# A change to a kernel

A Trainium2 kernel in Tile. Each change is traced through the code before it is run; then its result is given, and at the end why.

## The inputs

From the reference program:

~~~python
D_MODEL = 1024
BATCH = 1
SEQ = 256
DEPTH = 2
EPS = 1e-6
HEAD_DIM = 64
ATTN_Q_HEADS = 8
ATTN_KV_HEADS = 2
ATTN_GROUP = ATTN_Q_HEADS // ATTN_KV_HEADS
ATTN_WIDTH = ATTN_Q_HEADS * HEAD_DIM
KV_WIDTH = ATTN_KV_HEADS * HEAD_DIM
WINDOW = 128
ATTN_BLOCK = WINDOW
ROPE_THETA = 10000.0
SSM_HEADS = 8
SSM_HEAD_DIM = 64
SSM_WIDTH = SSM_HEADS * SSM_HEAD_DIM
SSM_GROUPS = 2
SSM_HEADS_PER_GROUP = SSM_HEADS // SSM_GROUPS
SSM_STATE = 128
CONV_WIDTH = 4
CONV_CH = SSM_WIDTH + 2 * SSM_GROUPS * SSM_STATE
CHUNK = 128
MIX_WIDTH = ATTN_WIDTH + SSM_WIDTH
IN_WIDTH = ATTN_WIDTH + 2 * KV_WIDTH + SSM_WIDTH + CONV_CH + SSM_HEADS
IN_SPLITS = [ATTN_WIDTH,
             ATTN_WIDTH + KV_WIDTH,
             ATTN_WIDTH + 2 * KV_WIDTH,
             ATTN_WIDTH + 2 * KV_WIDTH + SSM_WIDTH,
             ATTN_WIDTH + 2 * KV_WIDTH + SSM_WIDTH + CONV_CH]
FFN_DIM = 2816
N_EXPERTS = 8
TOP_K = 2
EXPERT_DIM = 3584
MOE_BLOCK = 256
N_DENSE = (DEPTH + 1) // 2
~~~

The reference program's inputs, by name, type and shape:

~~~text
x: float32 [1, 256, 1024]
c: float32 [1, 1024]
positions: int32 [1, 256]
ada_w: float32 [2, 1024, 6144]
ada_b: float32 [2, 6144]
norm_mix_g: float32 [2, 1024]
norm_ffn_g: float32 [2, 1024]
w_in: float32 [2, 1024, 2312]
w_out: float32 [2, 1024, 1024]
attn_sinks: float32 [2, 8]
conv_w: float32 [2, 4, 1024]
conv_b: float32 [2, 1024]
dt_bias: float32 [2, 8]
a_log: float32 [2, 8]
d_skip: float32 [2, 8]
ssm_norm_g: float32 [2, 512]
ffn_w_gate: float32 [1, 1024, 2816]
ffn_w_up: float32 [1, 1024, 2816]
ffn_w_down: float32 [1, 2816, 1024]
router_w: float32 [1, 1024, 8]
moe_w_gate: float32 [1, 8, 1024, 3584]
moe_w_up: float32 [1, 8, 1024, 3584]
moe_w_down: float32 [1, 8, 3584, 1024]
final_norm_g: float32 [1024]
~~~

## The kernel

This version passes the check below. Parts that the changes do not touch are left out, as marked.

~~~python
import numpy as np
from contextlib import ExitStack
import concourse.bass as bass
import concourse.tile as tile
from concourse import mybir
F32 = mybir.dt.float32
F32R = mybir.dt.float32r
I32 = mybir.dt.int32
U32 = mybir.dt.uint32
AF = mybir.ActivationFunctionType
OP = mybir.AluOpType
AX = mybir.AxisListType
P = 128
D = 1024
KT = D // P
T = 256
# ... lines 17 to 19 left out
FFN = 2816
# ... lines 21 to 29 left out
def two_pi_parts():
    left = 2.0 * np.pi
    parts = []
    for bits in (9, 11, 11):
# ... lines 34 to 36 left out
        parts.append(float(v))
        left -= v
    parts.append(float(np.float32(left)))
# ... lines 40 to 47 left out
    def hi(self, k, a=0, b=None):
# ... lines 49 to 51 left out
class Stream:
# ... lines 53 to 57 left out
        self.tiles = {}
# ... lines 59 to 70 left out
            t = self.raw_pool.tile([P, RAW], F32, name="raw")
# ... lines 72 to 76 left out
                self.nc.sync.dma_start(dst, src)
            self.tiles[self.loaded] = t
            self.loaded += 1
    def _split(self):
        if self.split_unit is None:
            j = self.split_to
            while j < len(self.units) and self.units[j]["kind"] != "w":
                j += 1
            if j >= self.loaded:
                return False
            self.split_unit, self.split_half = j, 0
            self.parts[j] = []
        nc, j = self.nc, self.split_unit
        u, t = self.units[j], self.tiles[j]
        h = u["n"] // 2
        a = h * self.split_half
        hi = self.split_pool.tile([P, RAW // 2], F32R, name="hi")
        lo = self.split_pool.tile([P, RAW // 2], F32R, name="lo")
        nc.scalar.activation(hi[:, :h], t[:, a:a + h], AF.Copy)
        nc.vector.tensor_tensor(lo[:, :h], t[:, a:a + h], hi[:, :h].bitcast(F32), op=OP.subtract)
        self.parts[j].append((hi, lo))
        self.split_half += 1
        self.split_count += 1
        if self.split_half == 2:
            self.split_unit, self.split_to = None, j + 1
            self.release(j)
        return True
    def prime(self, n=LOOK):
        while self.split_count < self.used_count + n and self._split():
            pass
    def take_cols(self, tag):
        parts = self.take(tag, 2).parts
        return [[[parts[n][i][:, k * 512:(k + 1) * 512] for i in range(2)] for k in range(2)] for n in range(2)]
    def take(self, tag, nk):
        j = self.next
        u = self.units[j]
        assert u["kind"] == "w" and u["tag"] == tag, (u["tag"], tag)
        self.next += 1
        while j not in self.parts or len(self.parts[j]) < 2:
            assert self._split()
        return Weight(self.parts.pop(j), nk, u["n"] // nk)
    def used(self):
        self.used_count += 1
        self.prime()
    def take_raw(self, tag):
        j = self.next
        u = self.units[j]
        assert u["kind"] == "raw" and u["tag"] == tag, (u["tag"], tag)
        self.next += 1
        return j, self.tiles[j]
    def release(self, j):
        self.done[j] = True
        self.pump()
def trunk(ctx, tc, x, c, positions, ada_w, ada_b, norm_mix_g, norm_ffn_g, w_in, w_out, attn_sinks,
          conv_w, conv_b, dt_bias, a_log, d_skip, ssm_norm_g, ffn_w_gate, ffn_w_up, ffn_w_down,
          router_w, moe_w_gate, moe_w_up, moe_w_down, final_norm_g, inv_freq, out, dbg=None):
    nc = tc.nc
    V, A, G, PE = nc.vector, nc.scalar, nc.gpsimd, nc.tensor
    const = ctx.enter_context(tc.tile_pool(name="const", bufs=1))
    raw_pool = ctx.enter_context(tc.tile_pool(name="raws", bufs=RAW_BUFS))
    split_pool = ctx.enter_context(tc.tile_pool(name="splits", bufs=SPLIT_BUFS))
    act = ctx.enter_context(tc.tile_pool(name="act", bufs=1))
    psum = ctx.enter_context(tc.tile_pool(name="psum", bufs=1, space=bass.MemoryType.PSUM))
    def ps(tag):
        return psum.tile([P, 512], F32, name="ps_" + tag, tag=tag, bufs={"w": 3, "m": 3, "d": 1, "a": 1}[tag])
    def bcast_rows(src, n, off=0):
        return bass.AP(tensor=src.tensor, offset=src.offset + off, ap=[[0, P], [1, n]])
    units = []
    def add_w(tag, loads, n):
        units.append(dict(kind="w", tag=tag, loads=loads, n=n))
    def add_cols(tag, w2d, c0, width):
        for kh in range(2):
            src = w2d[kh * 512:(kh + 1) * 512, c0:c0 + width].rearrange("(k p) f -> p k f", p=P)
            add_w(tag, [(0, 4 * width, src)], 4 * width)
    def add_rows(tag, w2d, r0, nrow):
        src = w2d[r0:r0 + nrow * P, :].rearrange("(k p) f -> p k f", p=P)
        add_w(tag, [(0, nrow * D, src)], nrow * D)
# ... lines 154 to 160 stand in the diff
            if width == 256:
                src = w_in[l, :, c0:c0 + width].rearrange("(k p) f -> p k f", p=P)
                out_.append(lambda s=src, t=tag: add_w((t, l), [(0, 8 * 256, s)], 8 * 256))
            else:
                for kh in range(2):
                    src = w_in[l, kh * 512:(kh + 1) * 512, c0:c0 + width].rearrange("(k p) f -> p k f", p=P)
                    out_.append(lambda s=src, t=tag, w=width: add_w((t, l), [(0, 4 * w, s)], 4 * w))
        return out_
    FCH = [(i * 512, min(512, FFN - i * 512)) for i in range((FFN + 511) // 512)]
    def ffn_units():
        out_ = []
        for ci, (c0, w) in enumerate(FCH):
            for half in range(0, w, 256):
                for wt, tag in ((ffn_w_gate[0], "g"), (ffn_w_up[0], "u")):
                    src = wt[:, c0 + half:c0 + half + 256].rearrange("(k p) f -> p k f", p=P)
                    out_.append(lambda s=src, t=tag: add_w((t, "ffn"), [(0, 2048, s)], 2048))
                src = ffn_w_down[0, c0 + half:c0 + half + 256, :].rearrange("(k p) f -> p k f", p=P)
                out_.append(lambda s=src: add_w(("d", "ffn"), [(0, 2048, s)], 2048))
        return out_
# ... lines 180 to 186 stand in the diff
    for k in range(KT):
        add_ada(0, 0, k)
    for f in win_units(0):
        f()
    for k in range(KT):
        add_ada(0, 1, k)
    for k2 in range(4):
        add_ada_half(0, 0, k2)
    wo_units(0)
    for k2 in range(4):
        add_ada_half(0, 1, k2)
    n_ffn = 3 * FFN // 256
    n_late = 3 * KT
    ada_at = [(i + 1) * n_late // n_ffn - i * n_late // n_ffn for i in range(n_ffn)]
    n = 0
    for i, f in enumerate(ffn_units()):
        f()
        for _ in range(ada_at[i]):
            add_ada(1, n // KT, n % KT)
            n += 1
    for f in win_units(1):
        f()
    wo_units(1)
    def add_down(e, ch):
        for hf in range(2):
            r0 = ch * 512 + hf * 256
            if (e, ch, hf) == (NE - 1, 6, 1):
                src = moe_w_down[0, e, r0:r0 + 256, :].rearrange("(k p) f -> p k f", p=P)
                add_w(("d", e), [(n * D, (n + 1) * D, src[:, :, n * 512:(n + 1) * 512]) for n in range(2)], 2048)
            else:
                add_rows(("d", e), moe_w_down[0, e], r0, 2)
    pend_d = None
    for e in range(NE):
        for ch in range(7):
            for wt, tag in ((moe_w_gate, "g"), (moe_w_up, "u")):
                add_cols((tag, e), wt[0, e], ch * 512, 512)
            if pend_d is not None:
                add_down(*pend_d)
            pend_d = (e, ch)
    add_down(*pend_d)
    S = Stream(nc, raw_pool, split_pool, units)
    xtok = act.tile([P, 2, D], F32, name="xtok", tag="A8")
    for b in range(2):
        nc.sync.dma_start(xtok[:, b, :], x[0, b * P:(b + 1) * P, :])
    rows1 = act.tile([P, P], F32, name="rows1", tag="sq", bufs=3)
    rows2 = act.tile([P, P], F32, name="rows2", tag="sq", bufs=3)
    o = 0
    col = {}
    for nm, t, n in (("nmg", norm_mix_g, 16), ("nfg", norm_ffn_g, 16), ("ng", ssm_norm_g, 8),
                     ("cb", conv_b, 16), ("cw", conv_w, 64), ("fg", final_norm_g, 8)):
        src = bass.AP(tensor=t.tensor, offset=t.offset, ap=[[P, n], [1, P]])
        nc.scalar.dma_start(rows1[o:o + n, :], src)
        col[nm] = o
        o += n
    nc.scalar.dma_start(rows2[0:8, :], bass.AP(tensor=c.tensor, offset=c.offset, ap=[[P, 8], [1, P]]))
    nc.scalar.dma_start(rows2[8:104, :], bass.AP(tensor=ada_b.tensor, offset=ada_b.offset, ap=[[P, 96], [1, P]]))
    S.pump()
    small = const.tile([P, 4, DEPTH * 8], F32)
    for i, t in enumerate((attn_sinks, dt_bias, a_log, d_skip)):
        nc.scalar.dma_start(small[:, i, :], bcast_rows(t, DEPTH * 8))
    sink_bc, dtb_bc, alog_bc, dsk_bc = (small[:, i, :] for i in range(4))
    pos_i = const.tile([P, 2], I32)
    nc.scalar.dma_start(pos_i, bass.AP(tensor=positions.tensor, offset=positions.offset, ap=[[1, P], [P, 2]]))
    ifr = const.tile([P, 32], F32)
    nc.scalar.dma_start(ifr, bcast_rows(inv_freq, 32))
    rw = const.tile([P, KT, NE], F32)
    nc.scalar.dma_start(rw, router_w[0].rearrange("(k p) e -> p k e", p=P))
    jp = const.tile([P, P], F32)
    G.iota(jp, pattern=[[1, P]], base=0, channel_multiplier=-1, allow_small_or_imprecise_dtypes=True)
    iota_t = const.tile([P, T], F32)
    G.iota(iota_t, pattern=[[1, T]], base=0, channel_multiplier=0, allow_small_or_imprecise_dtypes=True)
    ident = const.tile([P, P], F32)
    V.tensor_scalar(ident, jp, 0.0, None, op0=OP.is_equal)
    tri = const.tile([P, P], F32)
    V.tensor_scalar(tri, jp, 0.0, None, op0=OP.is_ge)
    before = const.tile([P, P], F32)
    V.tensor_scalar(before, jp, 0.0, None, op0=OP.is_gt)
# ... lines 264 to 287 left out
    V.tensor_scalar(half, half, 0.5, None, op0=OP.mult)
# ... lines 289 to 295 left out
    cth = act.tile([P, KT], F32, name="cth", tag="amp", bufs=2)
    A.activation(cth, ct, AF.Tanh)
    V.scalar_tensor_tensor(ct, cth, 1.0, ct, op0=OP.add, op1=OP.mult)
# ... lines 299 to 345 left out
    def ada_late(l, g, k):
        j, t = S.take_raw(("ada", l, g, k))
        if k == 0:
            ada_acc[g] = act.tile([P, 2048], F32, name="adacc", tag=("A8", "B8", "xbc")[g])
# ... lines 350 to 358 left out
    def ada_out(l, g, p):
        r = act.tile([P, 512], F32, name="adar", tag="adar")
        A.activation(r, p, AF.Copy)
# ... lines 362 to 367 left out
    def ada_half(l, part, k2):
# ... lines 369 to 379 left out
        if k2 == 3:
            r = act.tile([P, 512], F32, name="adar", tag="adar")
            A.activation(r, p, AF.Copy)
# ... lines 383 to 409 left out
    class Norm:
        def __init__(self):
            self.p = None
        def add(self, k):
            if self.p is None:
                self.p = ps("m")
            sq = act.tile([P, T], F32, name="sq", tag="sq", bufs=3)
            A.activation(sq, xT[:, k, :], AF.Square)
            i = k % 4
            PE.matmul(self.p[32 * i:32 * i + 32, 0:T], ones[:, 0:32], sq, start=(k < 4), stop=(k >= 4))
        def rstd(self):
            part = act.tile([P, T], F32, name="npart", tag="kT")
            A.activation(part, self.p[:, 0:T], AF.Copy)
# ... lines 423 to 432 left out
    def make_amp(l, which):
        amp = act.tile([P, KT], F32, name="amp", tag="amp", bufs=2)
# ... lines 435 to 437 left out
    def modulate(norm, l, which, amp):
        r = norm.rstd_bc()
        hi = act.tile([P, KT, T], F32R, name="act_hi", tag="act_hi")
        lo = act.tile([P, KT, T], F32R, name="act_lo", tag="act_lo")
        sh = mod(l, 3 * which)
        for k in range(KT):
            t = act.tile([P, T], F32, name="nt", tag="sq", bufs=3)
            V.scalar_tensor_tensor(t, xT[:, k, :], amp[:, k:k + 1], r, op0=OP.mult, op1=OP.mult)
            A.activation(hi[:, k, :], t, AF.Identity, bias=sh[:, k:k + 1])
            V.scalar_tensor_tensor(lo[:, k, :], t, sh[:, k:k + 1], hi[:, k, :].bitcast(F32), op0=OP.add, op1=OP.subtract)
        return hi, lo
    def mm3(o_, s_hi, s_lo, m_hi, m_lo, start, stop):
        PE.matmul(o_, s_hi, m_hi, start=start, stop=False, skip_group_check=True)
        PE.matmul(o_, s_hi, m_lo, start=False, stop=False, skip_group_check=True)
        PE.matmul(o_, s_lo, m_hi, start=False, stop=stop, skip_group_check=True)
    chains = []
    def spawn(gen):
        chains.append([gen, 0])
    def tick(n=1):
        for _ in range(n):
            for ch in list(chains):
                if ch[1] > 0:
                    ch[1] -= 1
                    continue
                try:
                    w_ = next(ch[0])
                    ch[1] = (w_ or 1) - 1
                except StopIteration:
                    chains.remove(ch)
    def drain():
        while chains:
            tick()
    def feat_tile(l, h, tag, width, extra):
        hi, lo = h
        b0, b1 = ps("w"), ps("w")
        bx = ps("m") if extra else None
        for kh in range(2):
            w = S.take((tag, l), 4)
            for hf in range(2):
                if extra:
                    for k in (2 * hf, 2 * hf + 1):
                        kk_ = kh * 4 + k
                        mm3(bx[0:8, 0:T], w.hi(k, 512, 520), w.lo(k, 512, 520), hi[:, kk_, :], lo[:, kk_, :],
                            kk_ == 0, kk_ == KT - 1)
                for i in range(4):
                    b = (b0, b1)[i // 2][:, (i % 2) * T:(i % 2 + 1) * T]
                    for k in (2 * hf, 2 * hf + 1):
                        kk_ = kh * 4 + k
                        mm3(b, w.hi(k, i * P, (i + 1) * P), w.lo(k, i * P, (i + 1) * P), hi[:, kk_, :], lo[:, kk_, :],
                            kk_ == 0 and i % 2 == 0, kk_ == KT - 1)
                    if i == 1:
                        tick()
                S.used()
                tick()
        return b0, b1, bx
    def tok_tile(l, h, tag, width):
        hi, lo = h
        bs = [ps("w"), ps("w")]
        nk = 2048 // width
        for kh in range(KT // nk):
            w = S.take((tag, l), nk)
            for hf in range(2):
                for b in range(2):
                    for k in range(hf * nk // 2, (hf + 1) * nk // 2):
                        kk_ = kh * nk + k
                        mm3(bs[b][:, 0:width], hi[:, kk_, b * P:(b + 1) * P], lo[:, kk_, b * P:(b + 1) * P],
                            w.hi(k), w.lo(k), kk_ == 0, kk_ == KT - 1)
                    if b == 0:
                        tick()
                S.used()
                tick()
        return bs
    def hv(t):
        return t.rearrange("p (h d) -> p h d", h=8)
    def per_head(t):
        return t[:, :, None].to_broadcast([P, 8, 64])
    def mixer(l, h):
        xbc = act.tile([P, 8, T], F32, name="xbc", tag="xbc")
        zy = act.tile([P, 2, 2, 512], F32, name="zy", tag="B8")
# ... lines 517 to 533 stand in the diff
        gs = act.tile([P, 2, 2], F32, name="gs", tag="gs")
        hp = act.tile([P, 512], F32, name="hp", tag="hp")
        dt = dv[:, 5, :]
        def rope(src, nh, b, dst):
            n = nh * 64
            m1 = act.tile([P, 512], F32, name="rm1", tag="rm", bufs=2)
            m2 = act.tile([P, 512], F32, name="rm2", tag="rm", bufs=2)
            sv = src.rearrange("p (h d) -> p h d", d=64)
            m1v = m1[:, 0:n].rearrange("p (h d) -> p h d", d=64)
            m2v = m2[:, 0:n].rearrange("p (h d) -> p h d", d=64)
            V.tensor_tensor(m1v, sv, cs2[:, 0, b, :][:, None, :].to_broadcast([P, nh, 64]), op=OP.mult)
            for a_, b_ in ((0, 32), (32, 0)):
                sn = cs2[:, 1, b, a_:a_ + 32][:, None, :].to_broadcast([P, nh, 32])
                V.tensor_tensor(m2v[:, :, a_:a_ + 32], sv[:, :, b_:b_ + 32], sn, op=OP.mult)
            if nh == 8:
                dv_, a_, b_ = (t.rearrange(f, g=2, d=64) for t, f in ((dst, "p (i g d) -> p g i d"),
                                                                     (m1[:, 0:n], "p (g i d) -> p g i d"),
                                                                     (m2[:, 0:n], "p (g i d) -> p g i d")))
                V.tensor_tensor(dv_, a_, b_, op=OP.add)
            else:
                V.tensor_tensor(dst, m1[:, 0:n], m2[:, 0:n], op=OP.add)
        units_a = ((1, 0, 0), (1, 0, 1), (0, 0, 0), (1, 1, 0), (1, 1, 1), (0, 1, 0))
        def k_chain(bs):
            for b in range(2):
                rope(bs[b][:, 0:P], 2, b, kr[:, b, :])
                A.activation(vtok[:, b, :], bs[b][:, P:2 * P], AF.Copy)
            yield 1
            p = ps("m")
            for b in range(2):
                PE.transpose(p[:, b * P:(b + 1) * P], kr[:, b, :], ident)
            yield 1
            late["kT"] = act.tile([P, T], F32, name="kT", tag="kT")
            A.activation(late["kT"], p[:, 0:T], AF.Copy)
            ready.add("k")
        def attn_unit(n, g, hf):
            kT = late["kT"]
            nk = T if n else P
            nh = 2 if n else 4
            sm = act.tile([P, 512], F32, name="sm", tag="sm", bufs=4)
            smv = sm.rearrange("p (a b) -> p a b", a=nh)
            bk = ps("m")
            bkv = bk.rearrange("p (a b) -> p a b", a=nh)
            PE.matmul(bk, identb, (amask2 if n else amask4).rearrange("p a b -> p (a b)"), start=True, stop=False,
                      skip_group_check=True)
            for j in range(nh):
                i = hf * 2 + j if n else j
                PE.matmul(bkv[:, j, :], qT[g * 64:(g + 1) * 64, i, n * P:(n + 1) * P], kT[g * 64:(g + 1) * 64, 0:nk],
                          start=False, stop=True, skip_group_check=True)
            yield 1
            st = act.tile([P, 4, 4], F32, name="st", tag="st", bufs=3)
            mx, es, rs, rd = (st[:, i_, 0:nh] for i_ in range(4))
            h0 = l * 8 + g * 4 + (hf * 2 if n else 0)
            skv = sink_bc[:, h0:h0 + nh]
            V.tensor_reduce(mx, bkv, axis=AX.X, op=OP.max)
            V.scalar_tensor_tensor(mx, mx, 0.125, skv, op0=OP.mult, op1=OP.max)
            V.tensor_tensor(es, skv, mx, op=OP.subtract)
            V.tensor_scalar(mx, mx, -1.0, None, op0=OP.mult)
            yield 1
            A.activation(es, es, AF.Exp)
            for j in range(nh):
                A.activation(smv[:, j, :], bkv[:, j, :], AF.Exp, bias=mx[:, j:j + 1], scale=0.125, accum_out=rs[:, j:j + 1])
            yield 1
            V.tensor_tensor(rs, rs, es, op=OP.add)
# ... lines 597 to 603 stand in the diff
                for j in range(nh):
                    o_ = (kb * nh + j) * P
                    PE.transpose(p_[:, o_:o_ + P], smv[:, j, kb * P:(kb + 1) * P], ident)
            yield 1
            pt = act.tile([P, nb, nh, P], F32, name="pt", tag="pt", bufs=2)
            A.activation(pt.rearrange("p a b t -> p (a b t)"), p_, AF.Copy)
            yield 1
            av = ps("m")
            for j in range(nh):
                o_ = av[64 * (j % 2):64 * (j % 2) + 64, (j // 2) * P:(j // 2 + 1) * P]
# ... lines 614 to 621 stand in the diff
            qrs = {}
            for b in (1, 0):
# ... lines 624 to 630 stand in the diff
                    PE.transpose(p[:, i * P:(i + 1) * P], qrs[b][:, i * P:(i + 1) * P], ident)
# ... lines 632 to 648 stand in the diff
                src = (b0, b1)[i // 2][:, (i % 2) * T:(i % 2 + 1) * T]
                ci = base + i
                cw = [vt[:, col["cw"] + (l * 4 + j) * 8 + ci:][:, 0:1] for j in range(4)]
                cb = vt[:, col["cb"] + l * 8 + ci:][:, 0:1]
                acc = xbc[:, ci, :]
                A.activation(acc, src, AF.Identity, scale=cw[3], bias=cb)
                for s_ in (1, 2, 3):
                    V.scalar_tensor_tensor(acc[:, s_:], src[:, :T - s_], cw[3 - s_], acc[:, s_:], op0=OP.mult, op1=OP.add)
                yield 1
            for i in range(base, base + 4, 2):
                th = act.tile([P, 512], F32, name="th", tag="rm", bufs=2)
                xv = xbc[:, i:i + 2, :].rearrange("p i t -> p (i t)")
                A.activation(th, xv, AF.Tanh)
                V.scalar_tensor_tensor(xv, th, 1.0, xv, op0=OP.add, op1=OP.mult)
        mts = {}
        mixed = []
        ready = set()
        def wait_for(*keys):
            while not all(k in ready for k in keys):
                yield 1
        def bc_chain(b0, b1, bx):
            v_, e_, u_, s_, q_, _ = (dv[:, i, :] for i in range(6))
            A.activation(dtr, bx[0:8, 0:T], AF.Copy)
            yield 1
            dt_ps = ps("m")
            for b in range(2):
                PE.transpose(dt_ps[:, b * 8:(b + 1) * 8], dtr[:, b * P:(b + 1) * P], ident[0:8, 0:8])
            yield 1
            V.tensor_tensor(v_.rearrange("p (b h) -> p b h", b=2), dt_ps[:, 0:16].rearrange("p (b h) -> p b h", b=2),
                            dtb_bc[:, hcols][:, None, :].to_broadcast([P, 2, 8]), op=OP.add)
            V.scalar_tensor_tensor(u_, v_, -1.0, v_, op0=OP.mult, op1=OP.min)
            A.activation(e_, u_, AF.Exp)
            yield from conv(b0, b1, 4)
            V.tensor_scalar(u_, e_, 2.0, None, op0=OP.add)
            V.reciprocal(u_, u_)
            V.tensor_tensor(s_, e_, u_, op=OP.mult)
            V.tensor_tensor(u_, s_, s_, op=OP.mult)
            V.tensor_scalar(q_, u_, 1.0 / 17, None, op0=OP.mult)
            yield 1
            for dd in (15, 13, 11, 9):
                V.scalar_tensor_tensor(q_, q_, 1.0 / dd, u_, op0=OP.add, op1=OP.mult)
            yield 1
            for dd in (7, 5, 3):
                V.scalar_tensor_tensor(q_, q_, 1.0 / dd, u_, op0=OP.add, op1=OP.mult)
            V.scalar_tensor_tensor(q_, q_, 1.0, s_, op0=OP.add, op1=OP.mult)
            V.tensor_scalar(v_, v_, 0.0, None, op0=OP.max)
            V.scalar_tensor_tensor(dt, q_, 2.0, v_, op0=OP.mult, op1=OP.add)
            V.tensor_tensor(dta.rearrange("p (b h) -> p b h", b=2), dt.rearrange("p (b h) -> p b h", b=2),
                            aneg[:, hcols][:, None, :].to_broadcast([P, 2, 8]), op=OP.mult)
            ready.add("dt")
            yield 1
            cb_ps = ps("m")
            for ch in range(2):
                for g in range(2):
                    i = ch * 2 + g
                    PE.matmul(cb_ps[:, i * P:(i + 1) * P], xbc[:, 4 + g, ch * P:(ch + 1) * P],
                              xbc[:, 6 + g, ch * P:(ch + 1) * P], start=True, stop=True)
            yield 1
            A.activation(cbm.rearrange("p i t -> p (i t)"), cb_ps, AF.Copy)
            ac_ps = ps("m")
            PE.matmul(ac_ps[:, 0:16], tri, dta, start=True, stop=True)
            yield 1
            V.tensor_copy(acs, ac_ps[:, 0:16])
            V.tensor_scalar(nacs, ac_ps[:, 0:16], -1.0, None, op0=OP.mult)
            bt_ps = ps("m")
            for g in range(2):
                PE.transpose(bt_ps[:, g * P:(g + 1) * P], xbc[:, 4 + g, 0:P], ident)
            yield 1
            A.activation(btok.rearrange("p g n -> p (g n)"), bt_ps[:, 0:2 * P], AF.Copy)
            A.activation(eac[:, 8:16], acs[:, 8:16], AF.Exp)
            yield 1
# ... lines 720 to 726 stand in the diff
            for h4 in range(4):
                hh = ch * 8 + g * 4 + h4
                PE.matmul(bc[:, h4 * P:(h4 + 1) * P], dta[:, hh:hh + 1].to_broadcast([P, P]), tri, start=False, stop=True,
                          skip_group_check=True)
            yield 1
            mt = act.tile([P, 4, P], F32, name="mt", tag="mt" if ch == 0 else "sm", bufs=2 if ch == 0 else 4)
            mts[ch, g] = mt
            for h4 in range(4):
                hh = ch * 8 + g * 4 + h4
                A.activation(mt[:, h4, :], bc[:, h4 * P:(h4 + 1) * P], AF.Exp, bias=nacs[:, hh:hh + 1])
            if ch == 0:
                ec = eac[:, g * 4:g * 4 + 4]
                V.tensor_tensor(ec, bc.rearrange("p (h t) -> p h t", h=4)[:, :, P - 1], acs[:, g * 4:g * 4 + 4], op=OP.subtract)
                A.activation(ec, ec, AF.Exp)
            yield 1
            G.tensor_tensor(mt, mt, cbm[:, ch * 2 + g, :][:, None, :].to_broadcast([P, 4, P]), op=OP.mult)
            ready.add(("decay", ch, g))
        def x_chain(b0, b1):
            yield from conv(b0, b1, 0)
            yield 1
            yield from wait_for("dt")
            xdd = act.tile([P, 512], F32, name="xdd", tag="xdd")
            for b in range(2):
                p = ps("m")
                for i in range(4):
                    PE.transpose(p[:, i * P:(i + 1) * P], xbc[:, i, b * P:(b + 1) * P], ident)
                yield 1
                V.tensor_tensor(hv(xd[:, b, :]), hv(p), per_head(dt[:, b * 8:(b + 1) * 8]), op=OP.mult)
                V.tensor_tensor(hv(xs[:, b, :]), hv(p), per_head(dsk_bc[:, hcols]), op=OP.mult)
# ... lines 756 to 762 stand in the diff
            for g in range(2):
                PE.matmul(st_ps[:, g * 256:(g + 1) * 256], btok[:, g, :], xdd[:, g * 256:(g + 1) * 256], start=True, stop=True)
            yield 1
            A.activation(hp, st_ps, AF.Copy)
            for ch in range(2):
                y = yv[:, ch, :]
                yield from wait_for(("decay", ch, 0), ("decay", ch, 1))
                yd = ps("m")
                for hh in range(8):
                    PE.matmul(yd[:, hh * 64:(hh + 1) * 64], mts[ch, hh // 4][:, hh % 4, :], xd[:, ch, hh * 64:(hh + 1) * 64],
                              start=True, stop=True)
                if ch == 1:
                    yoff = ps("m")
                    for g in range(2):
                        PE.matmul(yoff[:, g * 256:(g + 1) * 256], xbc[:, 6 + g, P:T], hp[:, g * 256:(g + 1) * 256],
                                  start=True, stop=True)
                yield 1
                V.tensor_tensor(y, yd, xs[:, ch, :], op=OP.add)
                if ch == 1:
                    t_ = act.tile([P, 512], F32, name="yo", tag="rm", bufs=2)
                    V.tensor_tensor(hv(t_), hv(yoff), per_head(eac[:, 8:16]), op=OP.mult)
                    V.tensor_tensor(y, y, t_, op=OP.add)
            ready.add("y")
        def ssm_out(g):
            yield from wait_for("y", ("z", g))
            yg = yv[:, :, g * 256:(g + 1) * 256]
            V.tensor_tensor(yg, yg, zs[:, :, g * 256:(g + 1) * 256], op=OP.mult)
            yield 1
            for ch in range(2):
                j_ = act.tile([P, 256], F32, name="gj", tag="gj")
                A.activation(j_, yg[:, ch, :], AF.Square, accum_out=gs[:, g, ch:ch + 1])
            yield 1
            r = rsqrt(gs[:, g, :], 0.25 / 256, 2, "g")
            yield 1
            for ch in range(2):
                V.tensor_scalar(yg[:, ch, :], yg[:, ch, :], r[:, ch:ch + 1], None, op0=OP.mult)
            yield 1
            p_ = ps("m")
            for i in range(2):
                for ch in range(2):
                    o_ = i * T + ch * P
                    PE.transpose(p_[:, o_:o_ + P], yg[:, ch, i * P:(i + 1) * P], ident)
            yield from wait_for("win")
            yield 1
            mhi, mlo = mixed
            for i in range(2):
                m_ = 4 + g * 2 + i
                gcol = vt[:, col["ng"] + l * 4 + g * 2 + i:][:, 0:1]
                A.activation(mhi[:, m_, :], p_[:, i * T:(i + 1) * T], AF.Copy, scale=gcol)
                V.scalar_tensor_tensor(mlo[:, m_, :], p_[:, i * T:(i + 1) * T], gcol, mhi[:, m_, :].bitcast(F32),
# ... lines 813 to 822 stand in the diff
        for g in range(2):
            bz = tok_tile(l, h, f"z{g}", 256)
            for b in range(2):
                zv = zs[:, b, g * 256:(g + 1) * 256]
                A.activation(zv, bz[b][:, 0:256], AF.Tanh, scale=0.5)
                V.scalar_tensor_tensor(zv, zv, 1.0, bz[b][:, 0:256], op0=OP.add, op1=OP.mult)
            ready.add(("z", g))
        mhi = act.tile([P, KT, T], F32R, name="mx_hi", tag="act_hi")
        mlo = act.tile([P, KT, T], F32R, name="mx_lo", tag="act_lo")
        mixed.extend((mhi, mlo))
        ready.add("win")
        return mhi, mlo, ready
    def out_proj(l, m, norm, route=None):
        mhi, mlo, ready = m
        banks = [ps("w"), ps("w"), ps("w"), ps("d")]
        for n, kp in enumerate(WO_ORDER):
            while (("mix", kp) if kp < 2 else ("ssm", kp - 2)) not in ready:
                tick()
            w = S.take(("wo", l), 2)
            if n == 3 and route:
                route.prepare()
            for k in range(2):
                kk_ = 2 * kp + k
                last = n == 3 and k == 1
                for m_ in range(8):
                    b = banks[m_ // 2][:, (m_ % 2) * T:(m_ % 2 + 1) * T]
                    mm3(b, w.hi(k, m_ * P, (m_ + 1) * P), w.lo(k, m_ * P, (m_ + 1) * P), mhi[:, kk_, :], mlo[:, kk_, :],
                        n == 0 and k == 0 and m_ % 2 == 0, last)
                    if last:
                        V.scalar_tensor_tensor(xT[:, m_, :], b, mod(l, 2)[:, m_:m_ + 1], xT[:, m_, :], op0=OP.mult, op1=OP.add)
                        norm.add(m_)
                        if route:
                            route.add(m_)
                    if m_ == 3:
                        tick()
                S.used()
                tick()
        assert not chains
    def ffn(h, fill):
        hi, lo = h
        fill = list(fill)
        dn = [ps("w"), ps("w"), ps("w"), ps("d")]
        nh = FFN // 256
        count = [0]
        def filler():
            count[0] += 1
            for _ in range(ada_at[count[0] - 1]):
                fill.pop(0)()
        def proj(tag, i):
            b = ps("m")
            w = S.take((tag, "ffn"), 8)
            for hf in range(2):
                for m_ in range(2):
                    for k in range(4 * hf, 4 * hf + 4):
                        mm3(b[:, m_ * T:(m_ + 1) * T], w.hi(k, m_ * P, (m_ + 1) * P), w.lo(k, m_ * P, (m_ + 1) * P),
                            hi[:, k, :], lo[:, k, :], k == 0 and m_ == 0, k == KT - 1)
                S.used()
            filler()
            return b
        def down(i, hh, hl):
            w = S.take(("d", "ffn"), 2)
            for k in range(2):
                for m_ in range(8):
                    mm3(dn[m_ // 2][:, (m_ % 2) * T:(m_ % 2 + 1) * T], w.hi(k, m_ * P, (m_ + 1) * P),
                        w.lo(k, m_ * P, (m_ + 1) * P), hh[:, k, :], hl[:, k, :],
                        i == 0 and k == 0 and m_ % 2 == 0, i == nh - 1 and k == 1)
                S.used()
            filler()
        for i in range(nh):
            g = proj("g", i)
            u = proj("u", i)
            sg = act.tile([P, 512], F32, name="sg", tag="rm", bufs=2)
            A.activation(sg, g, AF.Silu)
            V.tensor_tensor(sg, sg, u, op=OP.mult)
            hh = act.tile([P, 2, T], F32R, name="hh", tag="mt", bufs=2)
            hl = act.tile([P, 2, T], F32R, name="hl", tag="pt", bufs=2)
            sgv = sg.rearrange("p (a b) -> p a b", a=2)
            A.activation(hh, sgv, AF.Copy)
            V.tensor_tensor(hl, sgv, hh.bitcast(F32), op=OP.subtract)
# ... lines 902 to 911 left out
    def overflow_expert(e, ecol, slot, gfull, htok_h, htok_l):
# ... lines 913 to 924 left out
        V.tensor_scalar(ecol, ecol, 1.0, None, op0=OP.add)
# ... lines 926 to 930 left out
        xg = act.tile([P, KT, P], F32, name="oxg", tag="xbc")
# ... lines 932 to 939 left out
        def load(w, r0, c0):
            t = act.tile([P, 512], F32, name="ow", tag="sm", bufs=4)
# ... lines 942 to 944 left out
        for ch in range(7):
            gu = []
            for w in (moe_w_gate, moe_w_up):
# ... lines 948 to 950 left out
                gu.append(b)
            sg = act.tile([P, 512], F32, name="osg", tag="mt", bufs=2)
# ... lines 953 to 957 left out
            ht = act.tile([P, 512], F32, name="oht_", tag="pt", bufs=2)
# ... lines 959 to 964 left out
        for n in range(2):
            ys.append(act.tile([P, 512], F32, name="oys", tag="qr", bufs=2))
            V.tensor_scalar(ys[n], y[n], info[:, 1:2], None, op0=OP.mult)
        oht = act.tile([P, T], F32, name="ooht", tag="kT")
# ... lines 969 to 974 left out
    class Route:
        def __init__(self, amp, norm):
            self.amp, self.norm = amp, norm
        def prepare(self):
            amp, sh = self.amp, mod(1, 3)
            xr = act.tile([P, 2, KT, P], F32, name="xr", tag="xbc")
# ... lines 981 to 992 left out
            for hf in range(2):
# ... lines 994 to 997 left out
                A.activation(self.shb[:, hf * 512:(hf + 1) * 512], p_, AF.Copy)
            self.lg = ps("a")
            self.xp = []
        def add(self, k):
            for b in range(2):
                PE.matmul(self.lg[:, b * NE:(b + 1) * NE], xT[:, k, b * P:(b + 1) * P], self.rwa[:, k, :],
                          start=(k == 0 and b == 0), stop=(k == KT - 1), skip_group_check=True)
            if k % 4 == 3:
                hf = k // 4
                for b in range(2):
                    p_ = ps("d" if hf and b else "w")
                    for j in range(4):
                        PE.matmul(p_[:, j * P:(j + 1) * P], xT[:, hf * 4 + j, b * P:(b + 1) * P], self.diag[:, hf * 4 + j, :],
                                  start=True, stop=True)
                    self.xp.append((hf, b, p_))
    def moe(route):
# ... lines 1014 to 1023 left out
        slot = act.tile([P, 2, NE], F32, name="slot", tag="slot")
# ... lines 1025 to 1041 left out
        for hf, b, p_ in route.xp:
            sl = slice(hf * 512, (hf + 1) * 512)
            t = act.tile([P, 512], F32, name="ht", tag="sm", bufs=4)
            V.scalar_tensor_tensor(t, p_, r[:, b:b + 1], route.shb[:, sl], op0=OP.mult, op1=OP.add)
            A.activation(htok_h[:, b, sl], t, AF.Copy)
            (G if (hf, b) != (0, 1) else V).tensor_tensor(htok_l[:, b, sl], t, htok_h[:, b, sl].bitcast(F32), op=OP.subtract)
        V.tensor_tensor(dd[:, 0, :], mx[:, :, 1], mx[:, :, 0], op=OP.subtract)
# ... lines 1049 to 1078 left out
        def gather_part(oh, k2):
            for src, dst in ((htok_h, xg[0]), (htok_l, xg[1])):
# ... lines 1081 to 1089 left out
                else:
                    A.activation(d_, p_, AF.Copy)
# ... lines 1092 to 1112 left out
        def transp(sg):
# ... lines 1114 to 1116 left out
            hh = act.tile([P, 4, P], F32R, name="hh", tag="mt", bufs=2)
            hl = act.tile([P, 4, P], F32R, name="hl", tag="pt", bufs=2)
            pv = p_.rearrange("p (j s) -> p j s", j=4)
            A.activation(hh, pv, AF.Copy)
            V.tensor_tensor(hl, pv, hh.bitcast(F32), op=OP.subtract)
# ... lines 1122 to 1137 left out
        def combine(e, y):
            gcol = inf[:, e, 1:2]
            yh, yl = [], []
            for n_ in range(2):
                yh.append(act.tile([P, 512], F32R, name="yh", tag="sm", bufs=4))
                yl.append(act.tile([P, 512], F32R, name="yl", tag="sm", bufs=4))
                A.activation(yh[n_], y[n_], AF.Copy, scale=gcol)
                V.scalar_tensor_tensor(yl[n_], y[n_], gcol, yh[n_].bitcast(F32), op0=OP.mult, op1=OP.subtract)
# ... lines 1146 to 1163 left out
        for e in range(NE):
# ... lines 1165 to 1167 left out
            for ch in range(7):
# ... lines 1169 to 1180 left out
                sg = act.tile([P, 512], F32, name="sg", tag="rm", bufs=2)
# ... lines 1182 to 1198 left out
    def prefinish(e, inf):
        rows = act.tile([P, 2, D], F32, name="rows", tag="xbc")
        gate, fgb = rows[:, 0], rows[:, 1]
        nc.scalar.dma_start(fgb, bcast_rows(final_norm_g, D))
        for hf in range(2):
# ... lines 1204 to 1207 left out
            A.activation(gate[:, hf * 512:(hf + 1) * 512], p_, AF.Copy)
# ... lines 1209 to 1211 left out
        V.tensor_scalar(oht, iota_t, idx, None, op0=OP.is_equal)
        banks = {}
        for hf, b in ((0, 0), (0, 1), (1, 0)):
# ... lines 1215 to 1221 left out
    def finish(e, y, fin, inf, last_down):
# ... lines 1223 to 1230 left out
        for hf in range(2):
            sl = slice(hf * 512, (hf + 1) * 512)
            t = act.tile([P, 512], F32, name="yt", tag="sm", bufs=4)
            yh = act.tile([P, 512], F32R, name="yh", tag="qr", bufs=2)
            yl = act.tile([P, 512], F32R, name="yl", tag="rm", bufs=2)
            V.scalar_tensor_tensor(t, y[hf], gcol, gate[:, sl], op0=OP.mult, op1=OP.mult)
            A.activation(yh, t, AF.Copy)
            V.tensor_tensor(yl, t, yh.bitcast(F32), op=OP.subtract)
# ... lines 1239 to 1247 left out
        for b in range(2):
            for hf in range(2):
                sl = slice(hf * 512, (hf + 1) * 512)
                if hf:
                    A.activation(ot[:, b, sl], ot[:, b, sl], AF.Copy, scale=r[:, b:b + 1])
# ... lines 1253 to 1293 left out
def kernel(**inputs):
    import concourse.bacc as bacc
    from concourse.bass_utils import run_bass_kernel_spmd
    nc = bacc.Bacc("TRN2", target_bir_lowering=False, num_devices=1)
    arrays, args = {}, []
    for name in _INS:
        a = np.ascontiguousarray(inputs[name])
        arrays["in_" + name] = a
        args.append(nc.dram_tensor("in_" + name, a.shape, mybir.dt.from_np(a.dtype), kind="ExternalInput").ap())
    f = inv_freq_table()
    arrays["in_inv_freq"] = f
    args.append(nc.dram_tensor("in_inv_freq", f.shape, mybir.dt.from_np(f.dtype), kind="ExternalInput").ap())
    args.append(nc.dram_tensor("out_0", (1, T, D), F32, kind="ExternalOutput").ap())
# ... lines 1307 to 1310 left out
~~~

## The check

Each version is built for the chip and then run in the instruction-level simulator with its race detector on. The run must end, and the outputs must be finite and agree with the reference within bounds. A version can fail by a data race, a semaphore race, a deadlock, NaN or inf, wrong values, a read of memory that it has not written, or a refusal by the build. The simulator fills memory that was never written with NaN and refuses most reads of bytes that still belong to an earlier tile. Tile gives a tile its slot at its first write; tiles of one tag take their slots in the order in which the code first writes them, while other ready work may be reordered; a deadlock over slots is found when the kernel is built. The race detector takes semaphore waits and drains, with what follows from them, as order. Queue order serves between TensorE's matmuls and transposes, except in the row-tile case below; on another engine it does not order a compute instruction's write after an earlier compute instruction's read, whatever the distance. It also counts as data races, when nothing orders them, two engines on one PSUM bank and 32-partition quadrant, reads included; two matmuls from different row tiles of one tiling mode into one bank and quadrant; and two Pool instructions in which different Q7 cores both read or both write the same 16 partitions, the cores being counted from each operand's start partition. A wait on an engine's compute instruction covers its earlier compute instructions. Most reads of SBUF or PSUM bytes last written under another tensor's name are refused, padding included.

## Change 1, to the kernel above

~~~diff
--- before.py
+++ after.py
@@ -154,7 +154,7 @@
     def add_ada(l, g, k):
         units.append(dict(kind="raw", tag=("ada", l, g, k), n=2048,
                           loads=[(0, 2048, ada_w[l, k * P:(k + 1) * P, g * 2048:(g + 1) * 2048])]))
-    WIN = [("bc", 1792, 520), ("x", 1280, 512), ("q", 0, 512), ("kv", 512, 256), ("z0", 768, 256), ("z1", 1024, 256)]
+    WIN = [("q", 0, 512), ("kv", 512, 256), ("bc", 1792, 520), ("x", 1280, 512), ("z0", 768, 256), ("z1", 1024, 256)]
     def win_units(l):
         out_ = []
         for tag, c0, width in WIN:
@@ -180,7 +180,7 @@
     def add_ada_half(l, part, k2):
         src = ada_w[l, k2 * 2 * P:(k2 + 1) * 2 * P, 4096 + part * D:4096 + (part + 1) * D].rearrange("(k p) f -> p k f", p=P)
         units.append(dict(kind="raw", tag=("adah", l, part, k2), n=2048, loads=[(0, 2048, src)]))
-    WO_ORDER = (2, 3, 0, 1)
+    WO_ORDER = (0, 1, 2, 3)
     def wo_units(l):
         for kp in WO_ORDER:
             add_rows(("wo", l), w_out[l], kp * 256, 2)
@@ -517,17 +517,17 @@
         zs, yv = zy[:, 0], zy[:, 1]
         xx = act.tile([P, 2, 2, 512], F32, name="xx", tag="A8")
         xs, xd = xx[:, 0], xx[:, 1]
-        mix = xs.rearrange("p b (a t) -> p (b a) t", t=T)
+        mix = []
         vtok = act.tile([P, 2, P], F32, name="vtok", tag="vtok")
         kr = act.tile([P, 2, P], F32, name="kr", tag="kr")
-        qT = xbc[:, 0:4, :]
+        qT = yv.rearrange("p b (a t) -> p (b a) t", t=T)
         hcols = slice(l * 8, (l + 1) * 8)
         dv = act.tile([P, 6, 16], F32, name="dv", tag="dv")
         dta = act.tile([P, 16], F32, name="dta", tag="dta")
         acs = act.tile([P, 16], F32, name="acs", tag="acs")
         nacs = act.tile([P, 16], F32, name="nacs", tag="nacs")
         eac = act.tile([P, 16], F32, name="eac", tag="eac")
-        dtr = act.tile([8, T], F32, name="dtr", tag="kT")
+        dtr = act.tile([8, T], F32, name="dtr", tag="gj")
         late = {}
         cbm = act.tile([P, 4, P], F32, name="cbm", tag="cbm")
         btok = act.tile([P, 2, P], F32, name="btok", tag="btok")
@@ -597,7 +597,6 @@
             V.reciprocal(rd, rs)
             V.tensor_tensor(smv, smv, rd[:, :, None].to_broadcast([P, nh, nk]), op=OP.mult)
             yield 1
-            yield from wait_for("y")
             p_ = ps("m")
             nb = 2 if n else 1
             for kb in range(nb):
@@ -614,8 +613,8 @@
                 for kb in range(nb):
                     PE.matmul(o_, vtok[:, kb, g * 64:(g + 1) * 64], pt[:, kb, j, :], start=(kb == 0), stop=(kb == nb - 1))
             yield 1
-            m0 = g * 2 + (hf if n else 0)
-            A.activation(mix[:, m0:m0 + nh // 2, n * P:(n + 1) * P],
+            m0 = hf if n else 0
+            A.activation(mix[g][:, m0:m0 + nh // 2, n * P:(n + 1) * P],
                          av[:, 0:nh // 2 * P].rearrange("p (i t) -> p i t", t=P), AF.Copy)
             ready.add(("attn", n, g, hf))
         def q_chain(bsq):
@@ -624,7 +623,6 @@
                 qrs[b] = act.tile([P, 512], F32, name="qr", tag="qr", bufs=2)
                 rope(bsq[b], 8, b, qrs[b])
                 yield 1
-            yield from wait_for("xt")
             for b in (1, 0):
                 p = ps("m")
                 for i in range(4):
@@ -632,17 +630,17 @@
                 yield 1
                 A.activation(qT[:, :, b * P:(b + 1) * P], p.rearrange("p (i t) -> p i t", i=4), AF.Copy)
             yield from wait_for("k")
+            for g in range(2):
+                mix.append(act.tile([P, 2, T], F32, name="mix", tag="qr", bufs=2))
             for i, u in enumerate(units_a):
-                if i == 2:
-                    yield from wait_for("y")
                 spawn(attn_unit(*u))
                 yield 2
         def mix_chain(g):
             yield from wait_for("win", *(("attn",) + u for u in units_a if u[1] == g))
             mhi, mlo = mixed
             i = 2 * g
-            A.activation(mhi[:, i:i + 2, :], mix[:, i:i + 2, :], AF.Copy)
-            V.tensor_tensor(mlo[:, i:i + 2, :], mix[:, i:i + 2, :], mhi[:, i:i + 2, :].bitcast(F32), op=OP.subtract)
+            A.activation(mhi[:, i:i + 2, :], mix[g], AF.Copy)
+            V.tensor_tensor(mlo[:, i:i + 2, :], mix[g], mhi[:, i:i + 2, :].bitcast(F32), op=OP.subtract)
             ready.add(("mix", g))
         def conv(b0, b1, base):
             for i in range(4):
@@ -720,7 +718,7 @@
             for ch in range(2):
                 for g in range(2):
                     spawn(decay(ch, g))
-                    yield 3
+                    yield 1
         def decay(ch, g):
             bc = ps("m")
             PE.matmul(bc, identb, dmask4.rearrange("p a b -> p (a b)"), start=True, stop=False, skip_group_check=True)
@@ -756,7 +754,6 @@
                 if b == 0:
                     yield from wait_for(("decay", 0, 0), ("decay", 0, 1))
                     G.tensor_tensor(hv(xdd), hv(xd[:, 0, :]), per_head(eac[:, 0:8]), op=OP.mult)
-            ready.add("xt")
             yield from wait_for(("decay", 0, 0), ("decay", 0, 1))
             yield 1
             st_ps = ps("m")
@@ -813,10 +810,10 @@
                                        op0=OP.mult, op1=OP.subtract)
             ready.add(("ssm", g))
         S.prime()
+        spawn(q_chain(tok_tile(l, h, "q", 512)))
+        spawn(k_chain(tok_tile(l, h, "kv", 256)))
         spawn(bc_chain(*feat_tile(l, h, "bc", 520, True)))
         spawn(x_chain(*feat_tile(l, h, "x", 512, False)[:2]))
-        spawn(q_chain(tok_tile(l, h, "q", 512)))
-        spawn(k_chain(tok_tile(l, h, "kv", 256)))
         for g in range(2):
             spawn(ssm_out(g))
             spawn(mix_chain(g))
~~~

### Trace

1. Hunks in order.
 - `WIN`: the q and kv units move ahead of bc and x.
 - `WO_ORDER` becomes (0, 1, 2, 3).
 - `mix` becomes a list; `qT` moves from `xbc[:, 0:4, :]` to `yv` (second half of `zy`, tag B8); `dtr` moves from tag kT to tag gj.
 - `attn_unit` loses `wait_for("y")`; its output goes to `mix[g]`.
 - `q_chain` loses both waits ("xt", "y") and makes two `mix` tiles on tag qr, bufs 2.
 - `mix_chain` reads `mix[g]`.
 - The decay spawn gap goes from 3 ticks to 1; `ready.add("xt")` goes.
 - Spawn order: q, kv, bc, x.

2. Stream order. `take` asserts that the next unit's tag matches. The calls now run q (2 units), kv (1), bc (2), x (2), z0, z1, which is the new `WIN`. `wo_units` and `out_proj` both walk `WO_ORDER`, and `kk_ = 2 * kp + k` follows kp, so weights and `mhi` rows agree. `start` hangs on `n == 0` and `last` on `n == 3`, independent of kp. No mismatch.

3. Does `y` overwrite `qT` before some unit has read it? Both are bytes of `zy`, and Tile keeps trace order, so the tick count decides. Ticks: kv 4, bc 8 (call them 1–8), x 8 (9–16), z0 4 (17–20), z1 4 (21–24).
 - `q_chain`: kv ticks 1 and 2 rope, 3 transposes b=1, 4 copies b=1 and transposes b=0; tick 1 copies b=0, then it waits for "k".
 - `k_chain`: tick 1 rope, 2 transposes, 3 writes kT and adds "k".
 - `q_chain` at tick 4 makes `mix` and spawns unit 0; `yield 2` puts the other spawns at 6, 8, 10, 12, 14.
 - Score matmuls run at 5, 7, 9, 11, 13, 15.
 `x_chain` is spawned only after the x tile, so after tick 16. Its first write to `yv` is later still. Every read of `qT` is traced before it, and Tile orders the Vector write after the PE reads. The spawn position closes this.

4. Is `qT` whole before the scores? The b=1 and b=0 copies fill columns 128–255 and 0–127 of all four rows by tick 1; the first score is at tick 5. `yv.rearrange("p b (a t) -> p (b a) t", t=T)` merges b stride 512 with a stride 256, a legal merge. `zs` is the other half of `zy`, disjoint.

5. `mix` tiles. Each is [P, 2, 256] F32, 2 KiB, as is `qr`. The two `qr` tiles are last read by transposes traced at kv ticks 3 and 4, before any `mix` write. First writes are unit 0's at tick 12 for g=0 and later unit 3's for g=1, in allocation order. Coverage: (1,g,0) fills row 0, columns 128–255; (1,g,1) row 1, same columns; (0,g,0) rows 0–1, columns 0–127. `mix_chain` waits for all three and "win". No unwritten byte. Layer 1's `qr` follows layer 0's `mix_chain`, which out_proj forces through `("mix", kp)`.

6. PSUM tag m, three banks: can the denser schedule form a slot cycle? A unit starting at s writes bk at s, reads it at s+1 and s+2, writes p_ at s+4, reads it at s+5, writes av at s+6, reads it at s+7. `bx` is held from before tick 1 to tick 9.
 - Ticks 2–8: `bx` plus the k transpose, then bk0, then bk1 (bk0 is read by unit 0's Exp ahead of unit 1 in the same tick). At most two.
 - Tick 9: p_0 takes the third bank; unit 1's Exp frees bk1; bk2 is written; `bc_chain` frees `bx`.
 - Tick 11: bk2, dt_ps and av0 hold three, then p_1 wants a fourth. bk2's reader is unit 2's Exp, needing the third of four sm slots, and dt_ps's reader is a Vector add; neither depends on p_1. As other ready work may be reordered, p_1 is delayed, not locked.
 - Tick 13: av1, p_2, bk3, and bk3 is freed before bk4. Tick 15 is the same shape.
 - Ticks 18–20: cb_ps, ac_ps and bt_ps join av and p_ of the last units, never above three.
 No cycle there.

7. Tag w, three banks. kv's second bank needs a q bank, freed by rope, which needs no kv data. bc's second needs a kv bank, read at tick 1. x's second needs bc's b0, read by conv at ticks 11 and 12, independent of x. z0's second needs x's b0, read by `x_chain` conv at 17 and 18, independent of z0. All delays, not cycles.

8. Tags sm, mt, pt, st. sm0, sm1 and sm2 are freed by transposes at 9, 11 and 13; units write at 7, 9, 11, 13, 15, 17, so no more than two or three are live. Decays: spawned at 22, 23, 24, 25; banks written at 23, 24, 25, 26, each read one tick later. mt for ch 0 takes both mt slots at 24 and 25; ch 1 takes sm at 26 and 27, after the units are done. All four mts coexist in 2 + 2 slots and are freed by the yd matmuls, which wait for the decay flags. pt lives s+5 to s+6, two slots; st lives three ticks, three slots.

9. Decay gap of 1. `cbm`, `nacs` and `acs` are written before the first spawn (ticks 19–20); `eac[:, 8:16]` at 21. `x_chain` still waits for both ch 0 decays before `G.tensor_tensor(hv(xdd), ...)`. All Pool operands start at partition 0, so each Q7 core keeps its own partitions.

10. `dtr` on gj: [8, 256] F32 is 1 KiB, like `j_`. It is written at tick 9, read at 10; the first `j_` comes after "y". kT stays in its slot until tick 15, with no other kT-tag writer printed between.

11. Hazards of row tiles: `bk` still gets the K=128 mask and then one g's 64-row matmuls, lines the diff leaves alone; units of other g use other live banks. ACT reads `av` and writes SBUF `mix`: legal. "xt" has no remaining printed waiter.

12. `assert not chains`: the last wait is now `("ssm", 1)`. `ssm_out(1)` ends in the step that adds it; ssm 0 was waited for at n=2; `x_chain` ended at "y"; the mix chains ended at n=0 and n=1. `q_chain` ended at tick 16. The list is empty.

13. The ada work between the mixer and out_proj of layer 0 is left out, its banks included. At that point the live chains are the decays, `x_chain`, `ssm_out` and `mix_chain`.

14. Weighing: no printed line yields a fault. The riskiest new access is `qT` inside `yv`, closed by `x_chain` being spawned after the x tile, when the last score (tick 15) is traced. The next is the m bank shortage at tick 11, resolved by independent readers. The forecast is a pass, with leftover risk of a slot deadlock involving unseen lines.

Verdict before the run: it passes the check (chance of passing: 88 in 100).

### Result

The version passed the check.

## Why change 1 passed

A near version deadlocked:

~~~text
DeadlockException: Deadlock detected!
Tile dtr_369 (needed by I-769, InstActivation from kernel.py::669) is waiting for a slot of tag 'kT' of pool 'act' (bufs=1); all of that tag's slots are held by kT_622.
Tile hi_1541 (needed by I-1543, InstActivation from kernel.py::95) is waiting for a slot of tag 'hi' (without tag= or offset=, a tile's tag is its name) of pool 'splits' (bufs=5); all of that tag's slots are held by hi_1461, hi_1465, hi_1503, hi_1507, hi_1513.
[cut]
~~~

From that version to this one:

~~~diff
--- before.py
+++ after.py
@@ -528,5 +528,5 @@
         nacs = act.tile([P, 16], F32, name="nacs", tag="nacs")
         eac = act.tile([P, 16], F32, name="eac", tag="eac")
-        dtr = act.tile([8, T], F32, name="dtr", tag="kT")
+        dtr = act.tile([8, T], F32, name="dtr", tag="gj")
         late = {}
         cbm = act.tile([P, 4, P], F32, name="cbm", tag="cbm")
~~~

The place that could most easily have broken is the 'kT' tag, which has one slot. With q and kv spawned first, kT is written at bc tick 3 and read by the score matmuls up to tick 15, while `A.activation(dtr, bx[0:8, 0:T], AF.Copy)` is traced at tick 9. The line `dtr = act.tile([8, T], F32, name="dtr", tag="gj")` keeps the two apart. gj's other printed user, `j_`, is first written only after "y".

The near version differs in that line alone. Its message says dtr_369 waits for 'kT', held by kT_622. The rest of the cycle is read from the code, so likely: `dt_ps` transposes dtr and is first written at tick 10, ahead of the banks of units 3 to 5 (ticks 11, 13, 15) in the same three-bank tag "m". Those banks wait behind `dt_ps`, `dt_ps` waits for dtr, dtr for kT's release, and kT for those scores. The waiting 'hi' tile is likely a consequence, since later matmuls and splits stall behind it.

The deciding rule is the stated slot rule: first writes within a tag follow code order. In the original kernel dtr also had tag kT, but bc was spawned first, so dtr was read before kT was written.

On a chip. No chip run of this version is shown, and a pass in the simulator leaves that open.

The trace in hindsight. Step 10 decided it: it has dtr on gj written at tick 9 and read at 10, and kT holding its slot until tick 15. It did not say that the old tag would close a cycle through `dt_ps`; step 6 counted the "m" banks with dtr already free. Step 13's list of live chains is wrong: the ticks inside `mixer` end at 24, and `bc_chain` spawns the fourth decay only at tick 25, so `bc_chain` is also still live there; the verdict does not rest on it. The tick numbers recount: scores at 5 to 15 in twos, `dt_ps` written at 10, cb_ps at 18, decays spawned at 22 to 25. The pass settles the doubt over bank shortage at tick 11 and the slot deadlock feared in step 14. Step 13 rested on left-out lines, and step 12 leans on the unprinted code between mixer and out_proj.

To carry over. When chains that share a one-slot tag are spawned in a new order, check whether the later tile's first write now waits on readers that sit, in another tag's first-write order, behind that tile's own consumer.
